# A change to a kernel

A Trainium2 kernel in raw Bass. Each change is traced through the code before it is run; then its result is given, and at the end why.

## The inputs

From the reference program:

~~~python
D_MODEL = 2048
BATCH = 1
SEQ = 256
DEPTH = 2
MEM_TOKENS = 256
EPS = 1e-6
ROPE_THETA = 10000.0
Q_BLOCK = 128
MLA_HEADS = D_MODEL // 256
QK_NOPE_DIM = 128
QK_ROPE_DIM = 64
QK_HEAD_DIM = QK_NOPE_DIM + QK_ROPE_DIM
V_HEAD_DIM = 128
Q_LORA_RANK = D_MODEL // 4
KV_LORA_RANK = D_MODEL // 8
MLA_WIDTH = MLA_HEADS * V_HEAD_DIM
CONV_WIDTH = D_MODEL // 4
CONV_K = 3
MEM_HEADS = 4
MEM_HEAD_DIM = D_MODEL // 16
MEM_WIDTH = MEM_HEADS * MEM_HEAD_DIM
MIX_WIDTH = MLA_WIDTH + CONV_WIDTH + MEM_WIDTH
IN_SPLITS = (Q_LORA_RANK, KV_LORA_RANK, QK_ROPE_DIM, CONV_WIDTH, CONV_WIDTH, CONV_WIDTH, MEM_WIDTH, MIX_WIDTH)
IN_COLS = Q_LORA_RANK + KV_LORA_RANK + QK_ROPE_DIM + 3 * CONV_WIDTH + MEM_WIDTH + MIX_WIDTH
DEPTH_2 = 1
GRID_W = 64
CTX_LEN = 256
N_MIXERS = 3
N_MOD = 6
MLP_HIDDEN = 4 * D_MODEL
NORM_EPS = 1e-6
FNET_GROUPS = 8
FNET_GROUP_DIM = D_MODEL // FNET_GROUPS
HGRN_EXPAND = 128
HGRN_HEADS = D_MODEL // HGRN_EXPAND
HGRN_DK = HGRN_EXPAND
HGRN_CHUNK = 16
def setup_inputs(seed=0):
    out = dict(first_inputs(seed))
    for name, value in second_inputs(seed + 1).items():
        if name != "x":
            out[name + "_2"] = value
    return out
def setup_inputs(seed=0):
    import zlib
    import numpy as np
    out = dict(_drawn_inputs(seed))
    spreads = {}
    factors = {'q_norm_g': 8.0, 'kv_norm_g': 8.0, 'mem_norm_g': 8.0, 'b_mod_2': 6.4, 'norm_g_2': 4.31}
    for name, (base, spread) in spreads.items():
        noise = np.random.default_rng([zlib.crc32(name.encode()), seed]).standard_normal(out[name].shape)
        drawn = base * np.exp(spread * noise) if base else spread * noise
        out[name] = __import__('jax').numpy.asarray(drawn.astype(out[name].dtype))
    for name, factor in factors.items():
        out[name] = (out[name] * factor).astype(out[name].dtype)
    return out
~~~

## The kernel

This version passes the check below. Parts that the changes do not touch are left out, as marked.

~~~python
from contextlib import ExitStack
import concourse.bass as bass
from concourse import mybir
F32 = mybir.dt.float32
F32R = mybir.dt.float32r
I32 = mybir.dt.int32
BF16 = mybir.dt.bfloat16
ALU = mybir.AluOpType
ACT = mybir.ActivationFunctionType
AX_X = mybir.AxisListType.X
P = 128
D = 2048
SEQ = 256
MT = SEQ // P
KT = D // P
DEPTH = 2
HEADS, NOPE, ROPE, VD = 8, 128, 64, 128
QHEAD = NOPE + ROPE
QL, KVL = 512, 256
QLT, KVT = QL // P, KVL // P
CW = 512
CT = CW // P
MH = 4
MIX = HEADS * VD + CW + MH * P
FF = 4 * D
EPS = 1e-6
NMOD = 6
MODCOLS = NMOD * D
C_Q = 0
C_KV = C_Q + QL
C_GB = C_KV + KVL + ROPE
C_GC = C_GB + CW
C_XIN = C_GC + CW
C_QM = C_XIN + CW
C_GATE = C_QM + MH * P
UNITW = 2048
RAW = 4
HIR = 4
CREDIT = 8
AHEAD = 3
LO_POOL = 4
GROUPS = (
# ... lines 43 to 48 left out
NG = len(GROUPS)
UNIT_AT = [sum(g[3] for g in GROUPS[:i]) for i in range(NG + 1)]
LU = UNIT_AT[-1]
LH = 2 * LU
H_AT = [2 * u for u in UNIT_AT]
G_OF = {name: i for i, name in reversed(list(enumerate(g[0] for g in GROUPS)))}
assert LU % RAW == 0 and LH % HIR == 0 and NG % 2 == 1
def acc_of(g):
    return (g + 1) % 2
def group_of(s):
    return max(g for g in range(NG) if H_AT[g] <= s)
ACT_READS = [0, 0] + [g for g in range(1, NG) if GROUPS[g][0] not in ("xin", "gb")]
DVE_READS = [g for g in range(NG) if GROUPS[g][0] in ("uq", "xin", "gb", "gate", "wo")]
ACC_CREDIT = 2
MK_END = H_AT[1] - 2
READS_ACT, READS_DVE = len(ACT_READS), len(DVE_READS)
MU = 96
MCH = MU // 8
MRING = 3
MOD_LEAD = 4
def mod_unit(s):
    return MOD_AT.index(s) if s in MOD_AT else None
GATE_PART = (2, 0, 1, 3)
QK_AT = [59 + 3 * h for h in range(HEADS)] + [84 + 3 * h for h in range(MH)]
NH = HEADS + MH
PT_LAG, PV_LAG = 4, 6
SUM_LAG, ROT_LAG, ROW_LAG, HI_LAG = 2, 4, 7, 8
C_CONV = 2 * KT + QLT + KVT
G_CONST = C_CONV + 3 * CT + 10
MOD_AT = [s for s in range(H_AT[1], LH - 6) if not H_AT[G_OF["uq"]] <= s < H_AT[G_OF["xin"]] + 2
          and s - 1 not in H_AT[G_OF["gate"] + 1:G_OF["gate"] + 5] and s - 2 not in H_AT[G_OF["gate"] + 1:G_OF["gate"] + 5]][:MU]
assert len(MOD_AT) == MU
X_AT = 0
X_T_AT = 8
LAT_AT = (H_AT[G_OF["gc"] - 1], H_AT[G_OF["gc"]] + 1)
M3_BUSY = [q + PV_LAG for q in QK_AT] + [LAT_AT[1] + ROW_LAG]
MOD_T_AT = [min(t for t in range(MOD_AT[8 * c + 7] + 6, LH) if t - 1 not in M3_BUSY) for c in range(MCH)]
MEM_AT = {f: 4 * (f // 4 - 1) + f % 4 // 2 for f in range(4, KT)}
MEM_HEAD = {f: LH - 10 + 2 * f for f in range(4)}
ENDED = {H_AT[g + 1]: g for g in range(NG)}
PI = 3.1415925
INV_TURN = 0.15915494309189535
ROUNDER = 12582912.0
TURN_PARTS = (6.28125, 0.001934051513671875, 1.255422830581665e-06, 2.430840251310684e-10)
def half_of(s):
    g = GROUPS[group_of(s)]
    return g[2] * g[4] // 2
def build_program(nc, x, memt, positions, small, w_in, w_uq, w_ukv, w_mk, w_mv, w_o, post_g,
                  consts, rope_c, dft, cvec, bmod, ng2, w_mod, w_fnet, w_mlp_in, w_mlp_out, out):
    scratch = nc.dram_tensor("mod_rows", [2 * KT, P], F32).ap()
    ctx = ExitStack()
    with ctx:
        origin = nc.sbuf_base + (-nc.sbuf_base) % 64
        def at(name, shape, kb, dt=F32):
            return nc.alloc_sbuf_tensor_at(name, shape, dt, offset=origin + int(kb * 1024))
        def sem(name):
            return ctx.enter_context(nc.semaphore(name))
        Hhi = at("Hhi", [P, KT, SEQ], 0, F32R)
        Hlo = at("Hlo", [P, KT, SEQ], 16, F32R)
# ... lines 108 to 112 left out
        X = at("X", [P, MT, D], 112)
        A = 128
# ... lines 115 to 120 left out
        U = at("U", [P, CT, SEQ + 2], A + 6)
# ... lines 122 to 124 left out
        O = at("O", [P, KT, SEQ], A + 12)
# ... lines 126 to 128 left out
        V = at("V", [P, MT, HEADS * VD], A + 41)
# ... lines 130 to 134 left out
        mrow = at("mrow", [P, SEQ], A + 60)
# ... lines 136 to 138 left out
        sqlat = at("sqlat", [P, QLT + KVT, SEQ], A + 41)
        memx = at("memx", [P, KT, SEQ], 48)
        msq = at("msq", [P, KT, SEQ], 32)
        diag = at("diag", [P, MT, P], A + 12)
        csx = at("csx", [P, MT, 2 * SEQ], A + 14)
        otok = at("otok", [P, MT, D], A + 12)
        memh = at("memh", [P, 8, SEQ], A + 28, F32R)
        meml = at("meml", [P, 8, SEQ], A + 36, F32R)
        post = at("post", [P, D], A + 44)
        gate = at("gate", [P, CT, SEQ], A + 6)
        AB = at("AB", [P, KT, SEQ], 32)
        pq = at("pq", [P, 2, 2, SEQ], 48)
# ... lines 151 to 154 left out
        vtmp = at("vtmp", [P, 4, SEQ], A + 36)
        fin = at("fin", [P, MT, D], A + 36)
        modw = [at(f"modw{i}", [P, 1024], A + 61 + 4 * i) for i in range(MRING)]
        cs = at("cs", [P, MT, 2 * SEQ], A + 61)
        modacc = at("modacc", [P, 2, 512], A + 73)
        m = A + 77
        ident = at("ident", [P, P], m)
        ones = at("ones", [P, 8], m + 0.5)
        gs = at("gs", [P, G_CONST], m + 0.5625)
        modT = at("modT", [P, NMOD * KT], m + 0.8125)
        ngs = at("ngs", [P, 4 * KT], m + 1.1875)
        R = at("R", [P, 2 * KT], m + 1.4375)
        A1 = at("A1", [P, KT], m + 1.5625)
        S1 = at("S1", [P, KT], m + 1.625)
        A2 = at("A2", [P, KT], m + 1.6875)
        cv = at("cv", [P, 3 * KT], m + 1.75)
        ropev = at("ropev", [P, 2], m + 1.9375)
        sc = at("sc", [P, 64], m + 1.96875)
        SS, MS, RS = 0, 4, 8
        LS, LM, LR = 12, 16, 20
        NM, RSUM, RINV = 24, 28, 32
        PS = 36
        OS, OM, OR = 44, 46, 48
        POW, EPSC, MX = 50, 52, 54
        modS = at("modS", [P, 4 * MCH], m + 2.25)
        assert origin + (m + 2.4375) * 1024 <= nc.sbuf_top
        acc = [ctx.enter_context(nc.psum_tensor(f"acc{i}", [P, 1024], F32)) for i in range(2)]
        M = [ctx.enter_context(nc.psum_tensor(f"M{i}", [P, 512], F32)) for i in range(4)]
        MODCOL = 480
# ... lines 184 to 186 left out
        acc_act, acc_dve = sem("acc_act"), sem("acc_dve")
# ... lines 188 to 195 left out
        sq_step, pool_step = sem("sq_step"), sem("pool_step")
        mem_sq, mem_add, mem_sum, mem_ss, mem_rstd, mem_rot, mem_T, mem_row, mem_xn, mem_hi, mem_lo = map(sem, (
            "mem_sq", "mem_add", "mem_sum", "mem_ss", "mem_rstd", "mem_rot", "mem_T", "mem_row", "mem_xn", "mem_hi", "mem_lo"))
        x_ss, x_rstd, x_diag, x_T, x_hi, x_lo = map(sem, ("x_ss", "x_rstd", "x_diag", "x_T", "x_hi", "x_lo"))
        residual_done = sem("residual_done")
        LN = ("raw", "sq", "sum", "ss", "rstd", "rot", "row", "val", "hi", "lo")
        lat = [{n: sem(f"{w}_{n}") for n in LN} for w in ("q", "kv")]
# ... lines 203 to 207 left out
        row_sq, o_ss, o_rstd, x_new, zero_set = map(sem, ("row_sq", "o_ss", "o_rstd", "x_new", "zero_set"))
# ... lines 209 to 211 left out
        row_in = [sem(f"row_in{i}") for i in range(2)]
        csx_ready, ab_ps, ab_out, ab_val, f_ps, f_pq, f_mix, f_hi, f_lo = map(sem, (
            "csx_ready", "ab_ps", "ab_out", "ab_val", "f_ps", "f_pq", "f_mix", "f_hi", "f_lo"))
        x2_T, x2_val, x2_hi, x2_lo = map(sem, ("x2_T", "x2_val", "x2_hi", "x2_lo"))
        m_rel, m_sq, m_hi, m_lo = map(sem, ("m_rel", "m_sq", "m_hi", "m_lo"))
        fin_step = sem("fin_step")
        stored = sem("stored")
        FN_H, ML_H = DEPTH * LH, DEPTH * LH + 32
        LO0 = DEPTH * (LH - LH // LO_POOL)
        ACT0 = DEPTH * READS_ACT + ACC_CREDIT
        DVE0 = DEPTH * READS_DVE + ACC_CREDIT
        DVE1 = DVE0 + 4 + 1
        def load_unit(sp, base, u, dst, src):
            sp.wait_ge(half_used, base + 2 * (u - RAW) + 2 + CREDIT)
            sp.dma_start(dst, src).then_inc(raw_in[u % RAW], 16)
        def weight_rows(w, k0, nk, c0, n):
            return w[k0 * P:(k0 + nk) * P, c0:c0 + n].rearrange("(k p) n -> p k n", p=P)
        def slot(u, nk, n):
            return raw[u % RAW][:, 0:nk * n].rearrange("p (k n) -> p k n", k=nk)
        def split_hi(act, base, s, n):
            u = s // 2
            act.wait_ge(raw_in[u % RAW], 2 * base + 16 * (u // RAW + 1))
            act.wait_ge(half_used, base + s - HIR + 1 + CREDIT)
            nc.scalar.activation(whi[s % HIR][:, 0:n], raw[u % RAW][:, (s % 2) * n:(s % 2) * n + n],
                                 ACT.Copy).then_inc(hi_ready, 1)
        def split_lo(engine, unit, base, s, n, done):
            u = s // 2
            engine.wait_ge(hi_ready, base + s + 1)
            part = slice((s % 2) * n, (s % 2) * n + n)
            unit.tensor_tensor(wlo[u % RAW][:, part], raw[u % RAW][:, part],
                               whi[s % HIR][:, 0:n].bitcast(F32), ALU.subtract).then_inc(done, 1)
        def of_pool(s):
            return s % LO_POOL == LO_POOL - 1
        def mm(o, a, b, start, stop):
            return nc.tensor.matmul(o, a, b, start=start, stop=stop, skip_group_check=True)
        def halves(s, width, nk):
            n = nk * width
            hi = whi[s % HIR][:, 0:n].rearrange("p (k n) -> p k n", n=width)
            lo = wlo[s // 2 % RAW][:, (s % 2) * n:(s % 2) * n + n].rearrange("p (k n) -> p k n", n=width)
            return hi, lo
        def fm_half(s, ps, act_in, cols, k0, nk, first, last, width):
            hi, lo = halves(s, width, nk)
            ah, al = act_in
            for kk in range(nk):
                k = k0 + kk
                for t, col in enumerate(cols):
                    o = ps[:, t * SEQ:(t + 1) * SEQ]
                    mm(o, col(hi[:, kk, :]), ah[:, k, :], first and kk == 0 and t % 2 == 0, False)
                    mm(o, col(hi[:, kk, :]), al[:, k, :], False, False)
                    w = mm(o, col(lo[:, kk, :]), ah[:, k, :], False, last and kk == nk - 1)
            return w
        def tm_half(s, ps, act_in, k0, nk, first, last, width):
            hi, lo = halves(s, width, nk)
            ah, al = act_in
            for kk in range(nk):
                k = k0 + kk
                for t in range(MT):
                    o = ps[:, t * width:(t + 1) * width]
                    tok = slice(t * P, (t + 1) * P)
                    mm(o, ah[:, k, tok], hi[:, kk, :], first and kk == 0, False)
                    mm(o, ah[:, k, tok], lo[:, kk, :], False, False)
                    w = mm(o, al[:, k, tok], hi[:, kk, :], False, last and kk == nk - 1)
            return w
        def ukv_half(s, ps, k, first, last):
            hi, lo = halves(s, 512, 1)
            fm_half(s, ps, (kvh, kvl), [lambda w: w[:, 0:NOPE], lambda w: w[:, 256:256 + NOPE]], k, 1, first, last, 512)
            def vcols(w):
                return w[:, 0, :].rearrange("p (h c) -> p h c", h=2)[:, :, NOPE:NOPE + VD]
            for t in range(MT):
                o = ps[:, 512 + t * SEQ:512 + (t + 1) * SEQ].rearrange("p (h c) -> p h c", h=2)
                tok = slice(t * P, (t + 1) * P)
                mm(o, kvh[:, k, tok], vcols(hi), first and t == 0, False)
                mm(o, kvh[:, k, tok], vcols(lo), False, False)
                w = mm(o, kvl[:, k, tok], vcols(hi), False, last)
            return w
        four = [lambda w, t=t: w[:, t * P:(t + 1) * P] for t in range(4)]
        def normed_T(f):
            for t in range(MT):
                w = mm(M[f % 4][:, t * P:(t + 1) * P], X[:, t, f * P:(f + 1) * P], diag[:, t, :], t == 0, t == MT - 1)
            return w
        block = ctx.enter_context(nc.Block())
        @block.sync
        def _(sp):
# ... lines 295 to 298 left out
                def load_mem(b):
                    sp.dma_start(memr[:, b % 2, :, :], memt[4 * b:4 * b + 4].rearrange("k p n -> p k n")).then_inc(memr_in[b % 2], 16)
                def of_layer(w):
                    return w[bass.ds(l, 1)].rearrange("a k n -> (a k) n")
                w_mod_l = w_mod.rearrange("k (l n) -> l k n", l=DEPTH)[bass.ds(l, 1)].rearrange("a k n -> (a k) n")
                def load_mods(u):
                    for s in (2 * u - MOD_LEAD, 2 * u - MOD_LEAD + 1):
                        j = mod_unit(s)
                        if j is not None:
                            sp.wait_ge(mod_used, l * MU + j + 1)
                            sp.dma_start(modw[j % MRING][:, :].rearrange("p (k n) -> p k n", k=2),
                                         weight_rows(w_mod_l, 2 * (j % 8), 2, 512 * (j // 8), 512)).then_inc(mod_in[j % MRING], 16)
# ... lines 311 to 364 left out
            for i in range(2 * MT):
                sp.wait_ge(x_new, 2 * DEPTH + 4 + i + 1)
                t, c = i // 2, slice(i % 2 * (D // 2), (i % 2 + 1) * (D // 2))
                sp.dma_start(out[t * P:(t + 1) * P, c], X[:, t, c]).then_inc(stored, 16)
            sp.wait_ge(stored, 32 * MT)
        @block.gpsimd
        def _(pool):
            nc.gpsimd.memset(ones[:, :], 1.0).then_inc(ones_set, 1)
            nc.gpsimd.memset(sc[:, POW:POW + 2], -0.5).then_inc(pow_set, 1)
            nc.gpsimd.memset(sc[:, EPSC:EPSC + 2], EPS).then_inc(pow_set, 1)
            nc.gpsimd.memset(otok[:, :, :], 0.0).then_inc(zero_set, 1)
            pool.wait_ge(pow_set, 2)
            def rstd(s0, m0, r0, step, done):
                nc.gpsimd.tensor_tensor(sc[:, m0:m0 + 2], sc[:, s0:s0 + 2], sc[:, EPSC:EPSC + 2], ALU.add).then_inc(pool_step, 1)
                pool.wait_ge(pool_step, step)
                nc.gpsimd.tensor_tensor(sc[:, r0:r0 + 2], sc[:, m0:m0 + 2], sc[:, POW:POW + 2], ALU.pow).then_inc(done, 1)
            pool.wait_ge(mem_ss, 1)
            rstd(SS, MS, RS, 1, mem_rstd)
            pool.wait_ge(mem_row, 1)
            for f in range(8):
                nc.gpsimd.tensor_tensor(memr[:, f // 4, f % 4, :], memx[:, f, :], mrow[:, :], ALU.mult).then_inc(mem_xn, 1)
            with pool.Fori(0, DEPTH) as l:
                def norm_mem(b, n):
                    pool.wait_ge(memr_in[b % 2], 32 * l + 16 * n)
                    for i in range(4):
                        own = memr[:, b % 2, i, :]
                        nc.gpsimd.tensor_tensor(own, own, mrow[:, :], ALU.mult).then_inc(mem_xn, 1)
                for s in range(LH):
                    if s == 0:
                        pool.wait_ge(o_ss, l + 1)
                        rstd(OS, OM, OR, l * 4 + 2, o_rstd)
                    if of_pool(s + AHEAD):
                        split_lo(pool, nc.gpsimd, l * LH, s + AHEAD, half_of(s + AHEAD), lo_pool)
                    if s == 0:
                        norm_mem(2, 1)
                    if s == 2:
                        norm_mem(3, 1)
                    if s == X_AT + 4:
                        pool.wait_ge(x_ss, l + 1)
                        rstd(SS + 2, MS + 2, RS + 2, l * 4 + 3, x_rstd)
                    for i in range(2):
                        if s == LAT_AT[i] + SUM_LAG + 1:
                            pool.wait_ge(lat[i]["ss"], l + 1)
                            rstd(LS + 2 * i, LM + 2 * i, LR + 2 * i, l * 4 + 4 + i, lat[i]["rstd"])
                    if s == MEM_HEAD[0] - 4:
                        norm_mem(0, 2)
                        norm_mem(1, 2)
            n = DEPTH * 4 + 1
            for i in range(2):
                pool.wait_ge(o_ss, DEPTH + 1 + i)
                rstd(OS, OM, OR, n + 2 * i + 1, o_rstd)
                pool.wait_ge(x_ss, DEPTH + 1 + i)
                rstd(SS + 2, MS + 2, RS + 2, n + 2 * i + 2, x_rstd)
            for f in range(KT):
                pool.wait_ge(x2_hi, f + 1)
                nc.gpsimd.tensor_tensor(Hlo[:, f, :], vtmp[:, f % 4, :], Hhi[:, f, :].bitcast(F32), ALU.subtract).then_inc(x2_lo, 1)
            pool.wait_ge(o_ss, DEPTH + 3)
            rstd(OS, OM, OR, n + 5, o_rstd)
        @block.scalar
        def _(act):
            def squares(src, c, at_step, done, ready=None, ready_at=0):
                for t in range(MT):
                    act.wait_ge(sq_step, at_step + t + 1)
                    if ready is not None:
                        act.wait_ge(ready, ready_at + t + 1)
                    w = nc.scalar.activation(junk[:, :], src[:, t, :], ACT.Square, scale=D ** -0.5, accum_out=sc[:, c + t:c + t + 1])
                    w.then_inc(sq_step, 1)
                act.wait_ge(sq_step, at_step + MT + 1)
                act.sem_inc(done, 1)
            def flat(ap):
                return ap.rearrange("p h n -> p (h n)")
            def row_squares(tiles, n):
                for t in range(MT):
                    q = junk[:, t * 512 + 1024 * (n % 2):(t + 1) * 512 + 1024 * (n % 2)]
                    w = nc.scalar.activation(q, tiles[t], ACT.Square, scale=D ** -0.5,
                                             accum_out=sc[:, PS + 4 * t + n:PS + 4 * t + n + 1])
                    w.then_inc(row_sq, 1)
            def round_mem(base, of_layer, f):
                act.wait_ge(mem_xn, of_layer + f + 1)
                if f >= 8:
                    act.wait_ge(half_used, base + 4 * (f // 4 - 2) + 3 + f % 4 // 2 + CREDIT)
                nc.scalar.activation(memh[:, f % 8, :], memr[:, f // 4 % 2, f % 4, :], ACT.Copy,
                                     scale=gs[:, KT + f:KT + f + 1]).then_inc(mem_hi, 1)
# ... lines 448 to 581 left out
            act.wait_ge(r_T, 1)
            nc.scalar.activation(rows[:, :], M[0][0:2 * KT, 0:P], ACT.Copy).then_inc(rows_ready, 1)
            squares(X, SS + 2, DEPTH * 2, x_ss, x_new, DEPTH * 2)
            for g in range(KT // 2):
                act.wait_ge(ab_ps, g + 1)
                for f in (2 * g, 2 * g + 1):
                    w = nc.scalar.activation(AB[:, f, :], M[g % 4][:, f % 2 * SEQ:(f % 2 + 1) * SEQ], ACT.Copy, scale=A1[:, f:f + 1])
                w.then_inc(ab_out, 1)
            for g in range(KT // 2 + 2):
                if g < KT // 2:
                    act.wait_ge(f_ps, g + 1)
                    if g >= 2:
                        act.wait_ge(f_mix, g - 1)
                    nc.scalar.activation(flat(pq[:, g % 2, :, :]), M[g % 4][:, :], ACT.Copy).then_inc(f_pq, 1)
                if g >= 2:
                    act.wait_ge(f_mix, g - 1)
                    nc.scalar.activation(Hhi[:, 2 * g - 4:2 * g - 2, :], mix[:, g % 2, :, :], ACT.Copy).then_inc(f_hi, 1)
            for s in range(33):
                if s < 32:
# ... lines 601 to 604 left out
                    act.wait_ge(row_sq, 2 * (4 * DEPTH + s // 8 - 1) + 2)
                    act.sem_inc(acc_act, 1)
            squares(X, SS + 2, 2 + DEPTH * 2, x_ss, x_new, DEPTH * 2 + 2)
            for f in range(KT):
                act.wait_ge(x2_val, f + 1)
                nc.scalar.activation(Hhi[:, f, :], vtmp[:, f % 4, :], ACT.Copy).then_inc(x2_hi, 1)
            def mlp_round(q, ahead):
                base = ML_H + 64 * q
                for s in range(64):
                    if s + AHEAD < ahead:
                        split_hi(act, base, s + AHEAD, 1024)
                    if ahead == 64 and s in (41, 49, 57):
                        whole_squares(s // 8 - 5)
                    if s in (8, 16, 24, 32):
                        j = s // 8 - 1
                        act.wait_ge(half_used, base + s + CREDIT)
                        nc.scalar.activation(flat(rel[:, :, :]), acc[j % 2][:, :], ACT.Relu).then_inc(m_rel, 1)
                        act.wait_ge(m_sq, 4 * q + j + 1)
                        nc.scalar.activation(Yhi[:, 4 * j:4 * j + 4, :], sqr[:, :, :], ACT.Copy).then_inc(m_hi, 1)
            def whole_squares(j):
                act.wait_ge(acc_dve, DVE1 + 12 + j + 1)
                row_squares([otok[:, t, j * 512:(j + 1) * 512] for t in range(MT)], j)
# ... lines 627 to 631 left out
        def _(dve):
            def flat(ap):
                return ap.rearrange("p h n -> p (h n)")
            def tt(o, a, b, op):
                return nc.vector.tensor_tensor(o, a, b, op)
            def step(ins, n):
                ins.then_inc(rope_step, 1)
                dve.wait_ge(rope_step, n)
# ... lines 640 to 669 left out
            def residual(src, n):
                for t in range(MT):
                    nc.vector.scalar_tensor_tensor(X[:, t, :], src[t], sc[:, OR + t:OR + t + 1], X[:, t, :],
                                                   ALU.mult, ALU.add).then_inc(x_new, 1)
                for t in range(MT):
                    dve.wait_ge(x_new, 2 * n + t + 1)
                    dve.sem_inc(residual_done, 1)
            def x_diagonal():
                for t in range(MT):
                    w = nc.vector.tensor_scalar(diag[:, t, :], ident[:, :], sc[:, RS + 2 + t:RS + 3 + t], None, ALU.mult)
                w.then_inc(x_diag, 1)
            rows_of = [otok[:, t, :] for t in range(MT)]
            def scaled_rows(a, gain, n, squared):
                for t in range(MT):
                    dve.wait_ge(row_sq, squared + t + 1)
                    w = tt(otok[:, t, n * 512:(n + 1) * 512], a[:, t * 512:(t + 1) * 512], gain[:, n * 512:(n + 1) * 512], ALU.mult)
                return w
            def row_sums():
                return nc.vector.tensor_reduce(sc[:, OS:OS + 2], sc[:, PS:PS + 8].rearrange("p (t n) -> p t n", t=MT), AX_X, ALU.add)
            def mem_rest(of_layer, f):
                dve.wait_ge(mem_hi, of_layer + f + 1)
                nc.vector.scalar_tensor_tensor(meml[:, f % 8, :], memr[:, f // 4 % 2, f % 4, :], gs[:, KT + f:KT + f + 1],
                                               memh[:, f % 8, :].bitcast(F32), ALU.mult, ALU.subtract).then_inc(mem_lo, 1)
# ... lines 693 to 706 left out
            with dve.Fori(0, DEPTH) as l:
# ... lines 708 to 710 left out
                for s in range(LH + 1):
# ... lines 712 to 726 left out
                    if s == X_AT:
                        dve.wait_ge(o_rstd, l + 1)
                        dve.wait_ge(acc_dve, l * READS_DVE + ACC_CREDIT)
                        residual(rows_of, l)
                    for f in MEM_AT:
                        if s == MEM_AT[f]:
                            mem_rest(l * KT, f)
                    for f in MEM_HEAD:
                        if s == MEM_HEAD[f]:
                            mem_rest(l * KT + KT, f)
                    if s == X_AT + 5:
                        dve.wait_ge(x_rstd, l + 1)
                        x_diagonal()
                    if s == MOD_T_AT[-1] + 1:
                        dve.wait_ge(mod_out, l * MCH + MCH)
                        cols = modT[:, bass.ds(l * 4 * MCH, 4 * MCH)]
                        tt(cols, modS[:, :], cols, ALU.add).then_inc(mod_done, 1)
                    if X_T_AT <= s < X_T_AT + KT // 2:
                        for f in (2 * (s - X_T_AT), 2 * (s - X_T_AT) + 1):
                            dve.wait_ge(x_hi, l * KT + f + 1)
                            nc.vector.scalar_tensor_tensor(Hlo[:, f, :], M[f % 4][:, 0:SEQ], gs[:, f:f + 1],
                                                           Hhi[:, f, :].bitcast(F32), ALU.mult, ALU.subtract).then_inc(x_lo, 1)
                    j = mod_unit(s)
                    if j is not None:
# ... lines 751 to 858 left out
            def mod(i):
                return modT[:, i * KT:(i + 1) * KT]
            def ng(i):
                return ngs[:, i * KT:(i + 1) * KT]
# ... lines 863 to 866 left out
            nc.vector.scalar_tensor_tensor(A2[:, :], mod(4), 1.0, ng(2), ALU.add, ALU.mult)
            dve.wait_ge(o_rstd, DEPTH + 1)
            dve.wait_ge(acc_dve, DVE0)
            residual(rows_of, DEPTH)
            dve.wait_ge(x_rstd, DEPTH + 1)
            dve.wait_ge(dft_in, 16)
            for t in range(MT):
                w = nc.vector.tensor_scalar(csx[:, t, :], cs[:, t, :], sc[:, RS + 2 + t:RS + 3 + t], None, ALU.mult)
            w.then_inc(csx_ready, 1)
            for g in range(KT // 2):
                dve.wait_ge(ab_out, g + 1)
                tt(AB[:, 2 * g:2 * g + 2, 0], AB[:, 2 * g:2 * g + 2, 0], S1[:, 2 * g:2 * g + 2], ALU.add).then_inc(ab_val, 1)
            for g in range(KT // 2 + 2):
                if g >= 2:
                    dve.wait_ge(f_hi, g - 1)
                    tt(Hlo[:, 2 * g - 4:2 * g - 2, :], mix[:, g % 2, :, :], Hhi[:, 2 * g - 4:2 * g - 2, :].bitcast(F32),
                       ALU.subtract).then_inc(f_lo, 1)
                if g < KT // 2:
                    if g >= 2:
# ... lines 886 to 892 left out
            for s in range(33):
                if s < 32:
                    split_lo(dve, nc.vector, FN_H, s + AHEAD, 1024, lo_ready)
                if s and s % 8 == 0:
                    i = s // 8 - 1
                    if i == 0:
                        dve.wait_ge(row_in[0], 16)
                    scaled_rows(acc[i % 2], rowb[0], i, 2 * (4 * DEPTH + i)).then_inc(acc_dve, 1)
            row_sums().then_inc(o_ss, 1)
            dve.wait_ge(o_rstd, DEPTH + 2)
            dve.wait_ge(acc_dve, DVE0 + 4)
            residual(rows_of, DEPTH + 1)
            dve.wait_ge(x_rstd, DEPTH + 2)
            x_diagonal()
            for f in range(KT):
                dve.wait_ge(x2_T, f + 1)
                if f >= 4:
                    dve.wait_ge(x2_lo, f - 3)
                nc.vector.tensor_scalar(vtmp[:, f % 4, :], M[f % 4][:, 0:SEQ], A2[:, f:f + 1], modT[:, 3 * KT + f:3 * KT + f + 1],
                                        ALU.mult, ALU.add).then_inc(x2_val, 1)
            nc.vector.memset(otok[:, :, :], 0.0).then_inc(acc_dve, 1)
            def mlp_round(q, ahead):
                base = ML_H + 64 * q
                for s in range(65):
                    if s < 64 and s + AHEAD < ahead:
                        split_lo(dve, nc.vector, base, s + AHEAD, 1024, lo_ready)
                    if ahead == 64 and s in (42, 50, 58):
                        final_gain(s // 8 - 5)
                    if s in (8, 16, 24, 32):
                        j = s // 8 - 1
                        n = 4 * q + j + 1
                        dve.wait_ge(m_rel, n)
                        tt(flat(sqr[:, :, :]), flat(rel[:, :, :]), flat(rel[:, :, :]), ALU.mult).then_inc(m_sq, 1)
                        dve.wait_ge(m_hi, n)
                        tt(Ylo[:, 4 * j:4 * j + 4, :], sqr[:, :, :], Yhi[:, 4 * j:4 * j + 4, :].bitcast(F32),
                           ALU.subtract).then_inc(m_lo, 1)
                    if s in (40, 48, 56, 64):
                        j = s // 8 - 5
                        dve.wait_ge(half_used, base + s + CREDIT)
                        dve.wait_ge(acc_dve, DVE1 + 4 * q)
                        part = otok[:, :, j * 512:(j + 1) * 512]
                        tt(part, acc[j % 2][:, :].rearrange("p (t n) -> p t n", t=MT), part, ALU.add).then_inc(acc_dve, 1)
            def final_gain(j):
                if j == 0:
                    dve.wait_ge(row_in[1], 16)
                dve.wait_ge(acc_dve, DVE1 + 12 + j + 1)
                for t in range(MT):
                    c = slice(j * 512, (j + 1) * 512)
                    w = tt(fin[:, t, c], otok[:, t, c], rowb[1][:, c], ALU.mult)
                w.then_inc(fin_step, 1)
# ... lines 943 to 955 left out
        def _(pe):
# ... lines 957 to 967 left out
            with pe.Fori(0, DEPTH) as l:
                base = l * LH
                def mod_sums_read(s):
                    c = sum(t <= s for t in MOD_T_AT)
                    if c:
                        pe.wait_ge(mod_out, l * MCH + c)
                def wait_lo(s):
                    if of_pool(s):
                        pe.wait_ge(lo_pool, l * (LH // LO_POOL) + s // LO_POOL + 1)
                    else:
                        pe.wait_ge(lo_ready, l * (LH - LH // LO_POOL) + s + 1 - (s + 1) // LO_POOL)
                for s in range(LH + 1):
                    if X_T_AT <= s < X_T_AT + KT // 2:
                        if s == X_T_AT:
                            pe.wait_ge(x_diag, l + 1)
                            pe.wait_ge(mem_row, 1)
                        for f in (2 * (s - X_T_AT), 2 * (s - X_T_AT) + 1):
                            if f >= 4:
                                pe.wait_ge(x_lo, l * KT + f - 3)
                            normed_T(f).then_inc(x_T, 1)
                    for w, nt in ((0, QLT), (1, KVT)):
                        s0 = LAT_AT[w]
                        if s == s0 + SUM_LAG:
# ... lines 991 to 1105 left out
            pe.wait_ge(r_ready, 1)
            nc.tensor.transpose(M[0][0:2 * KT, 0:P], R[:, :], ident[:, :]).then_inc(r_T, 1)
            even, odd = slice(0, P + 1), slice(P + 1, SEQ)
            pe.wait_ge(csx_ready, 1)
            pe.wait_ge(rows_ready, 1)
            for g in range(KT // 2):
                if g >= 4:
                    pe.wait_ge(ab_out, g - 3)
                for j in range(2):
                    f = 2 * g + j
                    o = M[g % 4][:, j * SEQ:(j + 1) * SEQ]
                    for t in range(MT):
                        rows_in = X[:, t, f * P:(f + 1) * P]
                        mm(o[:, even], rows_in, csx[:, t, 0:P + 1], j == 0 and t == 0, False)
                        i = mm(o[:, odd], rows_in, csx[:, t, SEQ + 1:SEQ + P], False, t == MT - 1)
                i.then_inc(ab_ps, 1)
            pe.wait_ge(ab_out, KT // 2)
            for g in range(KT // 2):
                pe.wait_ge(ab_val, g + 1)
                if g >= 4:
                    pe.wait_ge(f_pq, g - 3)
                for j in range(2):
                    o = M[g % 4][:, j * SEQ:(j + 1) * SEQ]
                    for i in range(2):
                        mm(o[:, even], cs[:, i, j * P:(j + 1) * P], AB[:, 2 * g + i, even], j == 0 and i == 0, False)
                        w = mm(o[:, odd], cs[:, i, SEQ + j * P:SEQ + (j + 1) * P], AB[:, 2 * g + i, odd], False, i == 1)
                w.then_inc(f_ps, 1)
            for s in range(32):
                n = s // 8
                if s % 8 == 0:
                    pe.wait_ge(acc_act, ACT0 + n - 1)
                    pe.wait_ge(acc_dve, DVE0 + n - 1)
                pe.wait_ge(f_lo, min(s + 1, KT // 2))
                pe.wait_ge(lo_ready, LO0 + s + 1)
                tm_half(s, acc[n % 2], (Hhi, Hlo), 2 * (s % 8), 2, s % 8 == 0, s % 8 == 7, 512).then_inc(half_used, 1)
            pe.wait_ge(x_diag, DEPTH + 1)
            for f in range(KT):
                if f >= 4:
                    pe.wait_ge(x2_val, f - 3)
                normed_T(f).then_inc(x2_T, 1)
            with pe.Fori(0, 4) as q:
                base = ML_H + 64 * q
                for s in range(64):
                    n = s // 8
                    if s % 8 == 0 and n < 2:
                        pe.wait_ge(acc_dve, DVE1 + 4 * q + n - 1)
                    if s % 8 == 0 and 2 <= n < 6:
                        pe.wait_ge(m_rel, 4 * q + n - 1)
                    if s % 8 == 0 and n >= 6:
                        pe.wait_ge(acc_dve, DVE1 + 4 * q + n - 5)
                    if n < 1:
                        pe.wait_ge(x2_lo, 2 * s + 2)
                    if n == 4:
                        pe.wait_ge(m_lo, 4 * q + (s - 32) // 2 + 1)
# ... lines 1160 to 1166 left out
def kernel(**inputs):
# ... lines 1168 to 1171 left out
    def fm(v):
        return np.ascontiguousarray(np.moveaxis(v.reshape(*v.shape[:-1], -1, P), -1, -2))
# ... lines 1174 to 1179 left out
    sign = np.tile(np.repeat(np.array([-1.0, 1.0], np.float32), half), 2)
    rope_c = np.stack([np.tile(freq, P // half), sign], axis=1).astype(np.float32)
# ... lines 1182 to 1197 left out
    aps = {k: nc.dram_tensor(f"in_{k}", v.shape, mybir.dt.from_np(v.dtype), kind="ExternalInput").ap() for k, v in arrays.items()}
    out = nc.dram_tensor("out_0", [SEQ, D], F32, kind="ExternalOutput").ap()
# ... lines 1200 to 1203 left out
~~~

## The check

Each version is built for the chip and then run in the instruction-level simulator with its race detector on. The run must end, and the outputs must be finite and agree with the reference within bounds. A version can fail by a data race, a semaphore race, a deadlock, NaN or inf, wrong values, a read of memory that it has not written, or a refusal by the build. The simulator fills memory that was never written with NaN and refuses most reads of bytes that still belong to an earlier tile.

## Change 1, to the kernel above

~~~diff
--- before.py
+++ after.py
@@ -139,8 +139,9 @@
         sqlat = at("sqlat", [P, QLT + KVT, SEQ], A + 41)
         memx = at("memx", [P, KT, SEQ], 48)
         msq = at("msq", [P, KT, SEQ], 32)
-        diag = at("diag", [P, MT, P], A + 12)
-        csx = at("csx", [P, MT, 2 * SEQ], A + 14)
+        xn = at("xn", [P, MT, D], A + 12)
+        csx = at("csx", [P, MT, 2 * SEQ], A + 12)
+        xrot = at("xrot", [P, MT, P], A + 4)
         otok = at("otok", [P, MT, D], A + 12)
         memh = at("memh", [P, 8, SEQ], A + 28, F32R)
         meml = at("meml", [P, 8, SEQ], A + 36, F32R)
@@ -196,7 +197,7 @@
         sq_step, pool_step = sem("sq_step"), sem("pool_step")
         mem_sq, mem_add, mem_sum, mem_ss, mem_rstd, mem_rot, mem_T, mem_row, mem_xn, mem_hi, mem_lo = map(sem, (
             "mem_sq", "mem_add", "mem_sum", "mem_ss", "mem_rstd", "mem_rot", "mem_T", "mem_row", "mem_xn", "mem_hi", "mem_lo"))
-        x_ss, x_rstd, x_diag, x_T, x_hi, x_lo = map(sem, ("x_ss", "x_rstd", "x_diag", "x_T", "x_hi", "x_lo"))
+        x_ss, x_rstd, x_xn, x_T, x_hi, x_lo = map(sem, ("x_ss", "x_rstd", "x_xn", "x_T", "x_hi", "x_lo"))
         residual_done = sem("residual_done")
         LN = ("raw", "sq", "sum", "ss", "rstd", "rot", "row", "val", "hi", "lo")
         lat = [{n: sem(f"{w}_{n}") for n in LN} for w in ("q", "kv")]
@@ -212,7 +213,7 @@
         row_in = [sem(f"row_in{i}") for i in range(2)]
         csx_ready, ab_ps, ab_out, ab_val, f_ps, f_pq, f_mix, f_hi, f_lo = map(sem, (
             "csx_ready", "ab_ps", "ab_out", "ab_val", "f_ps", "f_pq", "f_mix", "f_hi", "f_lo"))
-        x2_T, x2_val, x2_hi, x2_lo = map(sem, ("x2_T", "x2_val", "x2_hi", "x2_lo"))
+        x2_T, x2_rot, x2_row, x2_rowed, x2_val, x2_hi, x2_lo = map(sem, ("x2_T", "x2_rot", "x2_row", "x2_rowed", "x2_val", "x2_hi", "x2_lo"))
         m_rel, m_sq, m_hi, m_lo = map(sem, ("m_rel", "m_sq", "m_hi", "m_lo"))
         fin_step = sem("fin_step")
         stored = sem("stored")
@@ -285,10 +286,8 @@
                 w = mm(o, kvl[:, k, tok], vcols(hi), False, last)
             return w
         four = [lambda w, t=t: w[:, t * P:(t + 1) * P] for t in range(4)]
-        def normed_T(f):
-            for t in range(MT):
-                w = mm(M[f % 4][:, t * P:(t + 1) * P], X[:, t, f * P:(f + 1) * P], diag[:, t, :], t == 0, t == MT - 1)
-            return w
+        def bank(g):
+            return acc[g // 2][:, g % 2 * 512:(g % 2 + 1) * 512] if g < 4 else M[g - 4][:, :]
         block = ctx.enter_context(nc.Block())
         @block.sync
         def _(sp):
@@ -374,10 +373,10 @@
             nc.gpsimd.memset(sc[:, EPSC:EPSC + 2], EPS).then_inc(pow_set, 1)
             nc.gpsimd.memset(otok[:, :, :], 0.0).then_inc(zero_set, 1)
             pool.wait_ge(pow_set, 2)
-            def rstd(s0, m0, r0, step, done):
-                nc.gpsimd.tensor_tensor(sc[:, m0:m0 + 2], sc[:, s0:s0 + 2], sc[:, EPSC:EPSC + 2], ALU.add).then_inc(pool_step, 1)
+            def rstd(s0, m0, r0, step, done, n=2):
+                nc.gpsimd.tensor_tensor(sc[:, m0:m0 + n], sc[:, s0:s0 + n], sc[:, EPSC:EPSC + n], ALU.add).then_inc(pool_step, 1)
                 pool.wait_ge(pool_step, step)
-                nc.gpsimd.tensor_tensor(sc[:, r0:r0 + 2], sc[:, m0:m0 + 2], sc[:, POW:POW + 2], ALU.pow).then_inc(done, 1)
+                nc.gpsimd.tensor_tensor(sc[:, r0:r0 + n], sc[:, m0:m0 + n], sc[:, POW:POW + n], ALU.pow).then_inc(done, 1)
             pool.wait_ge(mem_ss, 1)
             rstd(SS, MS, RS, 1, mem_rstd)
             pool.wait_ge(mem_row, 1)
@@ -410,16 +409,21 @@
                         norm_mem(0, 2)
                         norm_mem(1, 2)
             n = DEPTH * 4 + 1
-            for i in range(2):
-                pool.wait_ge(o_ss, DEPTH + 1 + i)
-                rstd(OS, OM, OR, n + 2 * i + 1, o_rstd)
-                pool.wait_ge(x_ss, DEPTH + 1 + i)
-                rstd(SS + 2, MS + 2, RS + 2, n + 2 * i + 2, x_rstd)
+            pool.wait_ge(o_ss, DEPTH + 1)
+            rstd(OS, OM, OR, n + 1, o_rstd)
+            for t in range(MT):
+                pool.wait_ge(sq_step, 2 * DEPTH + t + 2)
+                rstd(SS + 2 + t, MS + 2 + t, RS + 2 + t, n + 2 + t, x_rstd, 1)
+            pool.wait_ge(o_ss, DEPTH + 2)
+            rstd(OS, OM, OR, n + 4, o_rstd)
+            pool.wait_ge(x_ss, DEPTH + 2)
+            rstd(SS + 2, MS + 2, RS + 2, n + 5, x_rstd)
             for f in range(KT):
                 pool.wait_ge(x2_hi, f + 1)
-                nc.gpsimd.tensor_tensor(Hlo[:, f, :], vtmp[:, f % 4, :], Hhi[:, f, :].bitcast(F32), ALU.subtract).then_inc(x2_lo, 1)
+                nc.gpsimd.scalar_tensor_tensor(Hlo[:, f, :], vtmp[:, f % 4, :], modT[:, 3 * KT + f:3 * KT + f + 1],
+                                               Hhi[:, f, :].bitcast(F32), ALU.add, ALU.subtract).then_inc(x2_lo, 1)
             pool.wait_ge(o_ss, DEPTH + 3)
-            rstd(OS, OM, OR, n + 5, o_rstd)
+            rstd(OS, OM, OR, n + 6, o_rstd)
         @block.scalar
         def _(act):
             def squares(src, c, at_step, done, ready=None, ready_at=0):
@@ -585,14 +589,14 @@
             for g in range(KT // 2):
                 act.wait_ge(ab_ps, g + 1)
                 for f in (2 * g, 2 * g + 1):
-                    w = nc.scalar.activation(AB[:, f, :], M[g % 4][:, f % 2 * SEQ:(f % 2 + 1) * SEQ], ACT.Copy, scale=A1[:, f:f + 1])
+                    w = nc.scalar.activation(AB[:, f, :], bank(g)[:, f % 2 * SEQ:(f % 2 + 1) * SEQ], ACT.Copy, scale=A1[:, f:f + 1])
                 w.then_inc(ab_out, 1)
             for g in range(KT // 2 + 2):
                 if g < KT // 2:
                     act.wait_ge(f_ps, g + 1)
                     if g >= 2:
                         act.wait_ge(f_mix, g - 1)
-                    nc.scalar.activation(flat(pq[:, g % 2, :, :]), M[g % 4][:, :], ACT.Copy).then_inc(f_pq, 1)
+                    nc.scalar.activation(flat(pq[:, g % 2, :, :]), bank(g), ACT.Copy).then_inc(f_pq, 1)
                 if g >= 2:
                     act.wait_ge(f_mix, g - 1)
                     nc.scalar.activation(Hhi[:, 2 * g - 4:2 * g - 2, :], mix[:, g % 2, :, :], ACT.Copy).then_inc(f_hi, 1)
@@ -605,9 +609,11 @@
                     act.wait_ge(row_sq, 2 * (4 * DEPTH + s // 8 - 1) + 2)
                     act.sem_inc(acc_act, 1)
             squares(X, SS + 2, 2 + DEPTH * 2, x_ss, x_new, DEPTH * 2 + 2)
+            act.wait_ge(x2_row, 1)
+            nc.scalar.activation(mrow[:, :], M[3][:, SEQ:], ACT.Copy).then_inc(x2_rowed, 1)
             for f in range(KT):
                 act.wait_ge(x2_val, f + 1)
-                nc.scalar.activation(Hhi[:, f, :], vtmp[:, f % 4, :], ACT.Copy).then_inc(x2_hi, 1)
+                nc.scalar.activation(Hhi[:, f, :], vtmp[:, f % 4, :], ACT.Identity, bias=modT[:, 3 * KT + f:3 * KT + f + 1]).then_inc(x2_hi, 1)
             def mlp_round(q, ahead):
                 base = ML_H + 64 * q
                 for s in range(64):
@@ -674,10 +680,6 @@
                 for t in range(MT):
                     dve.wait_ge(x_new, 2 * n + t + 1)
                     dve.sem_inc(residual_done, 1)
-            def x_diagonal():
-                for t in range(MT):
-                    w = nc.vector.tensor_scalar(diag[:, t, :], ident[:, :], sc[:, RS + 2 + t:RS + 3 + t], None, ALU.mult)
-                w.then_inc(x_diag, 1)
             rows_of = [otok[:, t, :] for t in range(MT)]
             def scaled_rows(a, gain, n, squared):
                 for t in range(MT):
@@ -734,9 +736,10 @@
                     for f in MEM_HEAD:
                         if s == MEM_HEAD[f]:
                             mem_rest(l * KT + KT, f)
-                    if s == X_AT + 5:
-                        dve.wait_ge(x_rstd, l + 1)
-                        x_diagonal()
+                    for t in range(MT):
+                        if s == X_AT + 5 + t:
+                            dve.wait_ge(x_rstd, l + 1)
+                            nc.vector.tensor_scalar(xn[:, t, :], X[:, t, :], sc[:, RS + 2 + t:RS + 3 + t], None, ALU.mult).then_inc(x_xn, 1)
                     if s == MOD_T_AT[-1] + 1:
                         dve.wait_ge(mod_out, l * MCH + MCH)
                         cols = modT[:, bass.ds(l * 4 * MCH, 4 * MCH)]
@@ -868,11 +871,10 @@
             dve.wait_ge(o_rstd, DEPTH + 1)
             dve.wait_ge(acc_dve, DVE0)
             residual(rows_of, DEPTH)
-            dve.wait_ge(x_rstd, DEPTH + 1)
             dve.wait_ge(dft_in, 16)
             for t in range(MT):
-                w = nc.vector.tensor_scalar(csx[:, t, :], cs[:, t, :], sc[:, RS + 2 + t:RS + 3 + t], None, ALU.mult)
-            w.then_inc(csx_ready, 1)
+                dve.wait_ge(x_rstd, DEPTH + t + 1)
+                nc.vector.tensor_scalar(csx[:, t, :], cs[:, t, :], sc[:, RS + 2 + t:RS + 3 + t], None, ALU.mult).then_inc(csx_ready, 1)
             for g in range(KT // 2):
                 dve.wait_ge(ab_out, g + 1)
                 tt(AB[:, 2 * g:2 * g + 2, 0], AB[:, 2 * g:2 * g + 2, 0], S1[:, 2 * g:2 * g + 2], ALU.add).then_inc(ab_val, 1)
@@ -902,14 +904,18 @@
             dve.wait_ge(o_rstd, DEPTH + 2)
             dve.wait_ge(acc_dve, DVE0 + 4)
             residual(rows_of, DEPTH + 1)
-            dve.wait_ge(x_rstd, DEPTH + 2)
-            x_diagonal()
+            dve.wait_ge(x_rstd, DEPTH + 3)
+            for t in range(MT):
+                w = nc.vector.tensor_scalar(xrot[:, t, :], ident[:, :], 0.0, sc[:, RS + 2 + t:RS + 3 + t], ALU.mult, ALU.add)
+            w.then_inc(x2_rot, 1)
+            dve.wait_ge(x2_rowed, 1)
             for f in range(KT):
-                dve.wait_ge(x2_T, f + 1)
+                if f in (0, KT - 1):
+                    dve.wait_ge(x2_T, 1 if f == 0 else 2)
                 if f >= 4:
                     dve.wait_ge(x2_lo, f - 3)
-                nc.vector.tensor_scalar(vtmp[:, f % 4, :], M[f % 4][:, 0:SEQ], A2[:, f:f + 1], modT[:, 3 * KT + f:3 * KT + f + 1],
-                                        ALU.mult, ALU.add).then_inc(x2_val, 1)
+                nc.vector.scalar_tensor_tensor(vtmp[:, f % 4, :], bank(f // 2)[:, f % 2 * SEQ:(f % 2 + 1) * SEQ], A2[:, f:f + 1],
+                                               mrow[:, :], ALU.mult, ALU.mult).then_inc(x2_val, 1)
             nc.vector.memset(otok[:, :, :], 0.0).then_inc(acc_dve, 1)
             def mlp_round(q, ahead):
                 base = ML_H + 64 * q
@@ -979,12 +985,14 @@
                 for s in range(LH + 1):
                     if X_T_AT <= s < X_T_AT + KT // 2:
                         if s == X_T_AT:
-                            pe.wait_ge(x_diag, l + 1)
+                            pe.wait_ge(x_xn, 2 * l + 2)
                             pe.wait_ge(mem_row, 1)
                         for f in (2 * (s - X_T_AT), 2 * (s - X_T_AT) + 1):
                             if f >= 4:
                                 pe.wait_ge(x_lo, l * KT + f - 3)
-                            normed_T(f).then_inc(x_T, 1)
+                            for t in range(MT):
+                                i = nc.tensor.transpose(M[f % 4][:, t * P:(t + 1) * P], xn[:, t, f * P:(f + 1) * P], ident[:, :])
+                            i.then_inc(x_T, 1)
                     for w, nt in ((0, QLT), (1, KVT)):
                         s0 = LAT_AT[w]
                         if s == s0 + SUM_LAG:
@@ -1106,26 +1114,23 @@
             pe.wait_ge(r_ready, 1)
             nc.tensor.transpose(M[0][0:2 * KT, 0:P], R[:, :], ident[:, :]).then_inc(r_T, 1)
             even, odd = slice(0, P + 1), slice(P + 1, SEQ)
-            pe.wait_ge(csx_ready, 1)
+            pe.wait_ge(acc_dve, DVE0)
             pe.wait_ge(rows_ready, 1)
-            for g in range(KT // 2):
-                if g >= 4:
-                    pe.wait_ge(ab_out, g - 3)
-                for j in range(2):
-                    f = 2 * g + j
-                    o = M[g % 4][:, j * SEQ:(j + 1) * SEQ]
-                    for t in range(MT):
+            for t in range(MT):
+                pe.wait_ge(csx_ready, t + 1)
+                for g in range(KT // 2):
+                    for j in range(2):
+                        f = 2 * g + j
+                        o = bank(g)[:, j * SEQ:(j + 1) * SEQ]
                         rows_in = X[:, t, f * P:(f + 1) * P]
                         mm(o[:, even], rows_in, csx[:, t, 0:P + 1], j == 0 and t == 0, False)
                         i = mm(o[:, odd], rows_in, csx[:, t, SEQ + 1:SEQ + P], False, t == MT - 1)
-                i.then_inc(ab_ps, 1)
-            pe.wait_ge(ab_out, KT // 2)
+                    if t == MT - 1:
+                        i.then_inc(ab_ps, 1)
             for g in range(KT // 2):
                 pe.wait_ge(ab_val, g + 1)
-                if g >= 4:
-                    pe.wait_ge(f_pq, g - 3)
                 for j in range(2):
-                    o = M[g % 4][:, j * SEQ:(j + 1) * SEQ]
+                    o = bank(g)[:, j * SEQ:(j + 1) * SEQ]
                     for i in range(2):
                         mm(o[:, even], cs[:, i, j * P:(j + 1) * P], AB[:, 2 * g + i, even], j == 0 and i == 0, False)
                         w = mm(o[:, odd], cs[:, i, SEQ + j * P:SEQ + (j + 1) * P], AB[:, 2 * g + i, odd], False, i == 1)
@@ -1133,21 +1138,36 @@
             for s in range(32):
                 n = s // 8
                 if s % 8 == 0:
-                    pe.wait_ge(acc_act, ACT0 + n - 1)
-                    pe.wait_ge(acc_dve, DVE0 + n - 1)
+                    if n < 2:
+                        pe.wait_ge(f_pq, 2 * n + 2)
+                    else:
+                        pe.wait_ge(acc_act, ACT0 + n - 1)
+                        pe.wait_ge(acc_dve, DVE0 + n - 1)
                 pe.wait_ge(f_lo, min(s + 1, KT // 2))
                 pe.wait_ge(lo_ready, LO0 + s + 1)
                 tm_half(s, acc[n % 2], (Hhi, Hlo), 2 * (s % 8), 2, s % 8 == 0, s % 8 == 7, 512).then_inc(half_used, 1)
-            pe.wait_ge(x_diag, DEPTH + 1)
-            for f in range(KT):
-                if f >= 4:
-                    pe.wait_ge(x2_val, f - 3)
-                normed_T(f).then_inc(x2_T, 1)
+            def x2_tile(f, t):
+                return nc.tensor.transpose(bank(f // 2)[:, f % 2 * SEQ + t * P:f % 2 * SEQ + (t + 1) * P],
+                                           X[:, t, f * P:(f + 1) * P], ident[:, :])
+            for t in range(MT):
+                pe.wait_ge(x_new, 2 * (DEPTH + 1) + t + 1)
+                for f in range(KT - 1):
+                    w = x2_tile(f, t)
+            w.then_inc(x2_T, 1)
+            pe.wait_ge(x2_rot, 1)
+            for t in range(MT):
+                w = nc.tensor.transpose(M[3][:, SEQ + t * P:SEQ + (t + 1) * P], xrot[:, t, :], ident[:, :])
+            w.then_inc(x2_row, 1)
+            pe.wait_ge(x2_rowed, 1)
+            for t in range(MT):
+                w = x2_tile(KT - 1, t)
+            w.then_inc(x2_T, 1)
             with pe.Fori(0, 4) as q:
                 base = ML_H + 64 * q
                 for s in range(64):
                     n = s // 8
                     if s % 8 == 0 and n < 2:
+                        pe.wait_ge(x2_val, 4 * n + 4)
                         pe.wait_ge(acc_dve, DVE1 + 4 * q + n - 1)
                     if s % 8 == 0 and 2 <= n < 6:
                         pe.wait_ge(m_rel, 4 * q + n - 1)
~~~

### Trace

1. The hunks, in diff order.
 - Buffers: `diag` goes. `xn` is added at A+12 (16 KiB), `csx` moves from A+14 to A+12 (4 KiB), `xrot` is added at A+4 (1 KiB).
 - Semaphores: `x_diag` becomes `x_xn`; `x2_rot`, `x2_row`, `x2_rowed` are new.
 - `normed_T` is replaced by `bank(g)`: g 0..3 are halves of `acc`, g 4..7 are `M[0..3]`.
 - Pool: `rstd` takes a width; the tail has new steps; `Hlo` uses `scalar_tensor_tensor`.
 - ACT: `AB` and `pq` read `bank(g)`; new copy of M[3] into `mrow`; `Identity` with bias.
 - DVE: `xn` at s=5,6; `csx` per t; `xrot`; `vtmp` from `bank(f // 2)` and `mrow`.
 - PE: transposes of `xn` in the loop; the DFT has t outermost; the second transpose fills eight banks; waits on `f_pq` and `x2_val`.

2. Pool counts. With DEPTH=2, n=9. The tail steps are 10, 11, 12, 13, 14, 15, one `pool_step` increment each. `x_rstd` reaches 2 in the loop, then 3, 4 and 5. DVE waits `DEPTH + t + 1` = 3, 4 for `csx` and `DEPTH + 3` = 5 for `xrot`. `squares` with at_step 4 begins at `sq_step` 5, and its two activations raise it to 6 and 7. Pool waits `2 * DEPTH + t + 2` = 6, 7. The counts agree. Width 1 addresses columns 2/3, 6/7 and 10/11, so ACT writing column 3 does not touch column 2.

3. Does `xn` destroy `otok` (both A+12..A+28)? `residual(rows_of, l)` reads `otok` at s=0. `xn` waits `x_rstd` l+1, which follows `x_ss`, hence squares of X after the residual. ScalarE and VectorE are strict FIFO by the Trainium skill's TensorE page. The two `xn` writes give `x_xn` 2l+2, which PE awaits at s=8 before the first transpose. Other users of A+12..A+28 during s=5..15 are in omitted lines and stay open. The printed chain closes for `otok`.

4. `csx[:,0,:]` covers A+12..A+14 and `csx[:,1,:]` A+14..A+16, both inside `otok[:,0,:]`. The t=0 residual reads that row, and its `x_new` precedes `sq_step` 6 and `x_rstd` 3. Both writes are ordered after the read. FNet's own `otok` writes follow PE's use of `csx` through `ab_ps`, `f_lo` and the weight matmuls.

5. DFT banks. `acc` is two tensors of 1024 fp32, two banks each, so `bank(0..7)` names eight distinct banks. PE waits `acc_dve` DVE0, covering the last DVE reads. ACT's row squares come before them, since `scaled_rows` waits on `row_sq`. M[0] is released by `rows_ready`. For g=0: t=0, j=0, `even` starts and clears the bank; `odd` and j=1 overwrite on clear bits; t=1 adds. The same holds for g=4 and g=7, each in its own bank. `ab_ps` rises only at t=1, eight times.

6. The waits `ab_out` and `f_pq, g - 3` were removed. In the second DFT, `ab_val` g+1 follows `ab_out` g+1, which is ACT's finished read of that same bank. Bank g is not reused inside the stage. FNet's n=0 writes acc[0], banks 0 and 1, after `f_pq` 2; n=1 writes acc[1] after `f_pq` 4; n=2,3 keep the old waits. These reuses close.

7. Second transpose, entry. PE waits `x_new` 6+t+1 = 7, 8. `residual(rows_of, DEPTH + 1)` starts only after `acc_dve` DVE0+4, so acc's readers are done. M's `f_pq` reads ended before the last `f_lo`. For t=0 and 1, f runs 0..14; f=14 lands in M[3] columns 0..255. Then `x2_T` becomes 1.

8. Row broadcast. `xrot` is `ident * 0.0 + rstd`, every column holding the token's rstd. Its transposes land in M[3] columns 256..511. ACT copies that half to `mrow` after `x2_row` and raises `x2_rowed`. PE waits for this before overwriting the half with f=15. Values are right: x·A2·rstd, with the shift added by ACT's bias and again on Pool before subtracting `Hhi`. What lives at A+4 and beside `mrow` in the tail is omitted (partly left out: kernel).

9. DVE's reads against PE's last writes. After `x2_rowed` 1 PE runs `x2_tile(KT - 1, t)` for t=0,1, writing M[3] columns 256..511, then raises `x2_T` to 2. DVE also passes `x2_rowed` 1 and waits on `x2_T` only `if f in (0, KT - 1)`: value 1 at f=0 and 2 at f=15. At f=14 it reads `bank(7)[:, 0:256]`, which is M[3], with `x2_lo` 11 as its only wait. Is there an edge from PE's f=15 writes to that read? `x2_lo` 11 comes from Pool, after `x2_hi` 11 from ACT, after `x2_val` 11 from DVE. None passes through PE after `x2_rowed`. In the other direction PE waits on nothing from DVE f=14. So a TensorE write and a VectorE read of one bank, on the same partitions, are unordered.

10. Do disjoint columns save it? The Trainium skill's PSUM page says a collision is by bank and 32-partition quadrant, disjoint columns included, and that guards must be by bank. The kernel itself behaves that way: `scaled_rows` waits on `row_sq` even for read against read. In time PE probably finishes its two transposes while DVE is still on early f, so only a detector that judges by ordering, not by elapsed time, would report it. For f=0..13 the banks are 0..6, which PE does not write then.

11. Remaining places. MLP n=0 waits `x2_val` 4 (banks 0,1 read) and n=1 waits 8 (banks 2,3); later trips are already satisfied. `vtmp` slot reuse has `x2_lo` f-3. `mrow` is ordered by `x2_rowed` for DVE. No wait cycle appears: PE waits for `x2_rot` after giving x2_T 1, and DVE reaches `xrot` without needing `x2_T`. Whether Pool takes `scalar_tensor_tensor` with a pointer scalar, the Trainium skill does not say; its operands are all SBUF.

12. Weighing. The counts, values and other bank reuses hold. The one printed fault is M[3]: f=15's transposes against DVE's f=14 read, which no semaphore orders. Omitted buffer neighbours and the Pool instruction rank below it. The forecast is a PSUM bank conflict reported as a data race; the pass remains possible if only actual overlap in time counts.

Verdict before the run: it fails with a data race (chance of passing: 30 in 100).

### Result

The version was refused by the build.

~~~text
ValueError: I-2072: Engine Pool is invalid for TensorScalarPtr instruction. Must be DVE. A scalar_tensor_tensor runs only on the Vector engine (DVE), and the compiler refuses the program. Use nc.vector.scalar_tensor_tensor
  line 1220, in kernel: build_program(nc, **aps, out=out)
  line 369, in build_program: @block.gpsimd
  line 423, in _: nc.gpsimd.scalar_tensor_tensor(Hlo[:, f, :], vtmp[:, f % 4, :], modT[:, 3 * KT + f:3 * KT + f + 1],
~~~

## Trying a fix

The build refuses `nc.gpsimd.scalar_tensor_tensor` at line 423 of the kernel: I-2072 says TensorScalarPtr is invalid on Engine Pool and must be DVE. The change replaced Pool's `tensor_tensor` because `vtmp` no longer holds the shift, so `Hlo` must be `(vtmp + modT) - Hhi`. Step 11 left this open. The instruction has to move to `nc.vector`, after `x2_hi` for its tile and before its `vtmp` slot is rewritten. Running it two tiles behind the `vtmp` write supplies both without a wait cycle, and keeps the fused shift. The same DVE loop waits for `x2_T` 2 only at f=15, while f=14 reads M[3], the bank into which PE transposes f=15 (step 9); the wait must therefore come at f=14. No other printed Pool line uses `scalar_tensor_tensor`.

~~~diff
--- before.py
+++ after.py
@@ -419,8 +419,4 @@
             pool.wait_ge(x_ss, DEPTH + 2)
             rstd(SS + 2, MS + 2, RS + 2, n + 5, x_rstd)
-            for f in range(KT):
-                pool.wait_ge(x2_hi, f + 1)
-                nc.gpsimd.scalar_tensor_tensor(Hlo[:, f, :], vtmp[:, f % 4, :], modT[:, 3 * KT + f:3 * KT + f + 1],
-                                               Hhi[:, f, :].bitcast(F32), ALU.add, ALU.subtract).then_inc(x2_lo, 1)
             pool.wait_ge(o_ss, DEPTH + 3)
             rstd(OS, OM, OR, n + 6, o_rstd)
@@ -910,11 +906,17 @@
             w.then_inc(x2_rot, 1)
             dve.wait_ge(x2_rowed, 1)
-            for f in range(KT):
-                if f in (0, KT - 1):
-                    dve.wait_ge(x2_T, 1 if f == 0 else 2)
-                if f >= 4:
-                    dve.wait_ge(x2_lo, f - 3)
-                nc.vector.scalar_tensor_tensor(vtmp[:, f % 4, :], bank(f // 2)[:, f % 2 * SEQ:(f % 2 + 1) * SEQ], A2[:, f:f + 1],
-                                               mrow[:, :], ALU.mult, ALU.mult).then_inc(x2_val, 1)
+            for f in range(KT + 2):
+                if f < KT:
+                    if f in (0, KT - 2):
+                        dve.wait_ge(x2_T, 1 if f == 0 else 2)
+                    if f >= 4:
+                        dve.wait_ge(x2_lo, f - 3)
+                    nc.vector.scalar_tensor_tensor(vtmp[:, f % 4, :], bank(f // 2)[:, f % 2 * SEQ:(f % 2 + 1) * SEQ], A2[:, f:f + 1],
+                                                   mrow[:, :], ALU.mult, ALU.mult).then_inc(x2_val, 1)
+                if f >= 2:
+                    e = f - 2
+                    dve.wait_ge(x2_hi, e + 1)
+                    nc.vector.scalar_tensor_tensor(Hlo[:, e, :], vtmp[:, e % 4, :], modT[:, 3 * KT + e:3 * KT + e + 1],
+                                                   Hhi[:, e, :].bitcast(F32), ALU.add, ALU.subtract).then_inc(x2_lo, 1)
             nc.vector.memset(otok[:, :, :], 0.0).then_inc(acc_dve, 1)
             def mlp_round(q, ahead):
~~~

DVE now issues every `scalar_tensor_tensor`. `x2_lo` still reaches 16, and the wait for f-3 is met by the tile written two trips earlier, so no cycle arises. PE reaches `x2_T` 2 after `x2_rowed`, without DVE's later tiles, so the earlier wait at f=14 ends and orders M[3]. The remaining risk is what the refusal hid: likely neighbours of `xn`, `xrot` and `mrow` in left-out lines. A pass is more likely than not. Chance of passing: 72 in 100.

The patched version passed the check.

The run confirms that the build accepts the instruction on `nc.vector` and that the patched version, not run on a chip, passes the check. The patch cures the refusal and keeps the shift out of `vtmp`. It gives up Pool's part in forming `Hlo` here: DVE now forms `Hlo` between its own `vtmp` writes. The earlier `x2_T` wait was not tested alone, so neither the need for it nor the M[3] fault is proven by a run.

## Why change 1 failed

The instruction's kind and its engine decide: the build takes `scalar_tensor_tensor` on the Vector engine only. Operand values, memory and timing play no part. The rule comes from the build's message. Before the change the Pool line was a `tensor_tensor` of `vtmp` and `Hhi`, which sufficed because DVE had already added the shift into `vtmp`.

The trace in hindsight. Step 11 is where it went wrong. It reached the right instruction and left open whether Pool takes it, adding "its operands are all SBUF". That tests the memory and leaves the engine's legality open, and step 12 then ranked it below the M[3] pair. Step 12's sentence that M[3] is "the one printed fault" is false: the refused Pool line is printed in the diff. A refusal by the build comes before any simulated race, so the question deserved first place. The printed code gave a hint: the old Pool loop and `split_lo` on Pool use `tensor_tensor`, and the printed `scalar_tensor_tensor` calls of the kernel before the change (`residual`, `mem_rest`, the `Hlo` line at `X_T_AT` in the layer loop, the `A2` line) are all under `nc.vector`. That is a warning, not a proof.

The M[3] finding of steps 9 and 10 was not run, since no program was built. The patched version does not have it: `if f in (0, KT - 2)` makes f=14 wait for `x2_T` 2, after PE's f=15 transposes. The counts of steps 2 and 7 hold.

To carry over. When a change replaces an instruction on Pool by another kind, here `tensor_tensor` by `scalar_tensor_tensor`, settle first whether that engine accepts the kind: this build accepts `scalar_tensor_tensor` on the Vector engine only, and it refuses before any race can be seen.
